# A change to a kernel

A Trainium2 kernel in raw Bass. Each change is traced through the code before it is run; then its result is given, and at the end why.

## The inputs

From the reference program:

~~~python
D_MODEL = 1024
BATCH = 1
SEQ = 256
DEPTH = 1
MEM_LEN = 256
EPS = 1e-6
S5_WIDTH = 512
S5_GROUP = 16
S5_GROUPS = S5_WIDTH // S5_GROUP
S5_STATE = 64
SGU_WIDTH = 1024
SGU_HEADS = 8
SGU_HEAD_DIM = SGU_WIDTH // SGU_HEADS
CHUNK = 128
XATTN_HEADS = 4
XATTN_HEAD_DIM = D_MODEL // XATTN_HEADS
D_FF = ((8 * D_MODEL // 3 + 255) // 256) * 256
OFF_U = S5_WIDTH
OFF_V = OFF_U + SGU_WIDTH
OFF_GA = OFF_V + SGU_WIDTH
OFF_GB = OFF_GA + D_MODEL
IN_COLS = OFF_GB + D_MODEL
DEPTH_2 = 2
HEAD_DIM = 64
NA_HEADS = 8
NA_WIDTH = NA_HEADS * HEAD_DIM
GRID_W = 64
NA_KH_MAX = 8
NA_KW = 16
NA_QCOLS = 16
NA_KCOLS = NA_QCOLS + NA_KW
SW_HEADS = 8
SW_KV_HEADS = 2
SW_GROUP = SW_HEADS // SW_KV_HEADS
SW_WIDTH = SW_HEADS * HEAD_DIM
SW_KV_WIDTH = SW_KV_HEADS * HEAD_DIM
SW_WINDOW = 128
SW_BLOCK = 128
ROT_DIM = HEAD_DIM // 4
ROPE_THETA = 500000.0
OFF_QNA = NA_WIDTH
OFF_KNA = 2 * NA_WIDTH
OFF_VNA = 3 * NA_WIDTH
OFF_QSW = OFF_VNA + SW_WIDTH
OFF_KSW = OFF_QSW + SW_KV_WIDTH
def setup_inputs(seed=0):
    out = dict(first_inputs(seed))
    for name, value in second_inputs(seed + 1).items():
        if name != "x":
            out[name + "_2"] = value
    return out
def setup_inputs(seed=0):
    import zlib
    import numpy as np
    out = dict(_drawn_inputs(seed))
    spreads = {}
    factors = {'mix_norm_g': 4.813,
     's5_lam_re': 64.0,
     's5_lam_im': 25.248,
     's5_log_step': 28.939,
     's5_b_re': 40.496,
     's5_b_im': 40.928,
     's5_c_re': 40.96,
     's5_c_im': 40.208,
     'sgu_ln_g': 8.0,
     'sgu_ln_b': 8.0,
     'sgu_bias': 7.67,
     'xattn_norm_g': 8.0,
     'mem_norm_g': 8.0,
     'ffn_norm_g': 4.039,
     'final_norm_g': 2.759,
     'emb_ln_g_2': 2.87,
     'emb_ln_b_2': 2.811,
     'b_gate_2': 8.0,
     'na_rpb_2': 8.0,
     'sw_sink_2': 8.0,
     'w_branch_na_2': 3.361,
     'w_branch_sw_2': 4.879,
     'w_out_2': 2.759}
    for name, (base, spread) in spreads.items():
        noise = np.random.default_rng([zlib.crc32(name.encode()), seed]).standard_normal(out[name].shape)
        drawn = base * np.exp(spread * noise) if base else spread * noise
        out[name] = __import__('jax').numpy.asarray(drawn.astype(out[name].dtype))
    for name, factor in factors.items():
        out[name] = (out[name] * factor).astype(out[name].dtype)
    return out
~~~

## The kernel

This version passes the check below. Parts that the changes do not touch are left out, as marked.

~~~python
from contextlib import ExitStack
import numpy as np
import concourse.bass as bass
from concourse import mybir
P = 128
TOK = 256
TB = TOK // P
D = 1024
KD = D // P
SLOTS = 7
CHUNK_F = 2048
BANKS = 8
# ... lines 13 to 15 left out
F32 = mybir.dt.float32
F32R = mybir.dt.float32r
I32 = mybir.dt.int32
AX_X = mybir.AxisListType.X
# ... lines 20 to 25 stand in the diff
MOE_CHUNKS = 3 * MOE_PER
CAP = P
OVER = (2 * TOK) // (CAP + 1)
PASSES = MOE_E + OVER + 1
# ... lines 30 to 51 left out
    chunks, after = [], {}
# ... lines 53 to 61 left out
def plan_chunks():
# ... lines 63 to 71 left out
        c += [("k8", f"w_out_{layer}", i) for i in range(4)]
        if layer == 0:
            c += ffn_chunks("dense", FF_STEPS)
# ... lines 75 to 80 stand in the diff
        u.extend((name, i) for i in range(n))
    add("t_x", 4)
# ... lines 83 to 90 stand in the diff
    add("k", 4)
    add("v", 4)
    add("sgu", 4)
    add("pb", 4)
# ... lines 95 to 128 left out
CHUNK_AT = {c: n for n, c in enumerate(CHUNKS)}
UNITS = plan_units()
UNIT_AT = {u: n for n, u in enumerate(UNITS)}
MOE_C0 = CHUNK_AT[("k8", "moe_gate", 0)]
assert len(CHUNKS) % SLOTS == 0 and MOE_C0 % SLOTS == 0 and MOE_CHUNKS % SLOTS == 0 and len(CHUNK_AT) == len(CHUNKS) and len(UNIT_AT) == len(UNITS)
def build(nc, a, out, stop=None):
    with ExitStack() as ctx:
        def sb(name, shape, dt=F32):
            return ctx.enter_context(nc.sbuf_tensor(name, shape, dt))
# ... lines 138 to 141 left out
        ident = sb("ident", [P, P])
        gains = sb("gains", [P, 4, KD])
        s5d = sb("s5d", [P, 4])
# ... lines 145 to 147 left out
        mv = sb("mv", [P, TB, 2])
        ve = sb("ve", [P, TB])
        sd = sb("sd", [P, TB])
        rstd = sb("rstd", [P, TB])
# ... lines 152 to 157 stand in the diff
        rsum = sb("rsum", [P, 2, TB])
        esink = sb("esink", [P, 2, TB])
        rt = sb("rt", [P, 12, TB, 8])
        mask = rt[:, 11, :, :]
# ... lines 162 to 166 left out
        psum = ctx.enter_context(nc.psum_tensor("psum", [P, BANKS, BF], F32))
        with ExitStack() as early:
            def region(name, shape, dt=F32):
                return early.enter_context(nc.sbuf_tensor(name, shape, dt))
            big = region("big", [P, 16384])
            xT = region("xT", [P, KD, TOK])
            memT = region("memT", [P, KD, TOK])
            r_zu = region("r_zu", [P, 2048])
            r_zv = region("r_zv", [P, 2048])
            r_ga = region("r_ga", [P, 2048])
            r_gb = region("r_gb", [P, 2048])
            r_k = region("r_k", [P, 2048])
            r_v = region("r_v", [P, 2048])
            uT = region("uT", [P, 4, TOK])
# ... lines 181 to 194 left out
        e_h = sb("e_h", [P, 2, 256])
        eT_h = sb("eT_h", [P, 2, 2, P], F32R)
        eT_l = sb("eT_l", [P, 2, 2, P], F32R)
        def view(region, lo, size, pat, **kw):
# ... lines 199 to 214 stand in the diff
        gbT = view(r_gb, 0, 2048, "p (k t) -> p k t", t=TOK)
        kT = view(r_k, 0, 2048, "p (k t) -> p k t", t=TOK)
        v_t = view(r_v, 0, 2048, "p (b d) -> p b d", b=TB)
        ygT = memT[:, 0:4, :]
        yaT = memT[:, 4:8, :]
        sbias = yaT.rearrange("p a t -> p (a t)")
        prob = view(r_zv, 0, 1024, "p (n b m) -> p n b m", n=2, b=TB)
        probT = view(r_zv, 1024, 1024, "p (n b l) -> p n b l", n=2, b=TB)
        logit = uT[:, :, :].rearrange("p a t -> p (a t)").rearrange("p (n b m) -> p n b m", n=2, b=TB)
        qT = zuT
        oT = xT
        silu = view(r_zu, 0, 1024, "p (n m) -> p n m", n=2)
        hT = view(r_zu, 1024, 1024, "p (n j t) -> p n j t", n=2, j=2)
        nabias = [view(big, 4096 * m, 4096, "p (h b m) -> p h b m", h=8, b=TB) for m in range(2)]
        bc = view(big, 8192, 7168, "p (n d) -> p n d", d=D)
        swmask = big[:, 15360:15872].rearrange("p (b m) -> p b m", b=TB)
        rope = big[:, 15872:15904].rearrange("p (b c f) -> p b c f", b=TB, c=2)
        wr = big[:, 15904:15968].rearrange("p (k e) -> p k e", e=8)
        before = big[:, 15968:16096]
        iota = big[:, 16096:16224]
        qk_t = view(r_gb, 0, 1536, "p (b d) -> p b d", b=TB)
        rtmp = view(r_zv, 0, 2048, "p (n b m) -> p n b m", n=8, b=TB)
        qnT = view(r_zu, 0, 1024, "p (k t) -> p k t", t=TOK)
        knT = view(r_zu, 1024, 1024, "p (k t) -> p k t", t=TOK)
        v_na = view(r_v, 0, 1024, "p (b d) -> p b d", b=TB)
        onT = view(r_v, 1024, 1024, "p (k t) -> p k t", t=TOK)
        qsT = view(r_k, 0, 1024, "p (k t) -> p k t", t=TOK)
        ksT = r_k[:, 1024:1280]
        v_sw = view(r_k, 1280, 256, "p (b d) -> p b d", b=TB)
        osT = view(memT[:, :, :].rearrange("p a t -> p (a t)"), 0, 1024, "p (k t) -> p k t", t=TOK)
# ... lines 245 to 248 left out
        loads = {n: sem("ld_" + n) for n in (
            "x", "mem", "ident", "gains", "prm", "b", "lnv", "sgu", "sbias", "s5d", "cw", "bgate", "sink",
            "nab", "bc0", "bcn", "consts")}
        dve_step = sem("dve_step")
        scan_step = sem("scan_step")
# ... lines 254 to 262 left out
        cneg_ready = sem("cneg_ready")
# ... lines 264 to 302 left out
        def bank(u):
            return psum[:, UNIT_AT[u] % BANKS, :]
        def open_unit(pe, u):
            n = UNIT_AT[u]
            if n >= BANKS:
                pe.wait_ge(bank_free[n % BANKS], n // BANKS)
        def close_unit(last, u):
            last.then_inc(bank_full[UNIT_AT[u] % BANKS], 1)
        def take_unit(eng, u):
            n = UNIT_AT[u]
            eng.wait_ge(bank_full[n % BANKS], n // BANKS + 1)
        def free_unit(last, u):
            last.then_inc(bank_free[UNIT_AT[u] % BANKS], 1)
        def evacuated(eng, u):
            n = UNIT_AT[u]
            eng.wait_ge(bank_free[n % BANKS], n // BANKS + 1)
        def halves(ap):
            return ap.rearrange("p (b c) -> p b c", b=2)
# ... lines 321 to 360 left out
        def _(pool):
            for q in range(4):
                take_unit(pool, ("y", q))
            for m in range(2):
                pool.dma_start(nabias[m], a["na_bias"][m]).then_inc(loads["nab"], 16)
            for n in range(7):
                pool.dma_start(bc[:, n, :], a["bc"][n:n + 1, :].to_broadcast([P, D])).then_inc(loads["bc0"], 16)
            pool.dma_start(swmask, a["sw_mask"]).then_inc(loads["consts"], 16)
            pool.dma_start(rope, a["rope"]).then_inc(loads["consts"], 16)
            pool.dma_start(wr, a["router"]).then_inc(loads["consts"], 16)
            pool.dma_start(before, a["before"]).then_inc(loads["consts"], 16)
            pool.dma_start(iota, a["iota"]).then_inc(loads["consts"], 16)
            for n in range(4):
                pool.wait_ge(xn_ready, 5 + n // 2)
                pool.dma_start(bc[:, 3 + n, :], a["bc"][7 + n:8 + n, :].to_broadcast([P, D])
                               ).then_inc(loads["bcn"], 16)
        @block.tensor
        def _(pe):
# ... lines 379 to 429 left out
            def attention(name, heads, kd, q_of, k_of, v_of, o_rows, dblocks):
                g0 = head0[name]
                for i in range(heads + 2):
# ... lines 433 to 452 left out
                    if 0 <= i - 2 < heads:
# ... lines 454 to 457 left out
                        r0, rn = o_rows(i - 2)
# ... lines 459 to 467 left out
            def product_gu(b, w, full):
                for j in range(2):
                    for k in range(KD):
                        last = nc.tensor.matmul(psum[:, b, j * TOK:(j + 1) * TOK], w[:, k, j * P:(j + 1) * P],
                                                xT[:, k, :], start=(k == 0), stop=(k == KD - 1))
# ... lines 473 to 503 left out
            pe.wait_ge(loads["ident"], 16)
# ... lines 505 to 508 left out
            evacuated(pe, ("t_x", 3))
            for i in range(2):
                form_a(("xa", i), ("k8", "w_in", i), xT)
# ... lines 512 to 534 stand in the diff
                form_a(("ga", i), ("k8", "w_in", 10 + i), xT)
            for i in range(4):
                form_a(("gb", i), ("k8", "w_in", 14 + i), xT)
            evacuated(pe, ("t_mem", 3))
# ... lines 539 to 543 left out
            pe.wait_ge(loads["sgu"], 16)
            pe.wait_ge(loads["sbias"], 16)
            pe.wait_ge(ones_ready, 1)
            for u in range(4):
                open_unit(pe, ("sgu", u))
                for j in range(2):
                    hd = 2 * u + j
                    for b in range(TB):
                        o = bank(("sgu", u))[:, j * TOK + b * P:j * TOK + (b + 1) * P]
                        nc.tensor.matmul(o, zv[:, b, hd * P:(hd + 1) * P], sguT[:, hd, :], start=True, stop=False)
                        last = nc.tensor.matmul(o, ones[0:1, :], sbias[0:1, hd * P:(hd + 1) * P],
                                                start=False, stop=True)
                close_unit(last, ("sgu", u))
            evacuated(pe, ("sgu", 3))
# ... lines 558 to 574 stand in the diff
            pe.wait_ge(ya_ready, 2)
            for c in range(2):
                form_a4("pa", ("k4", "w_proj_a", c), yaT, 2 * c)
            pe.wait_ge(m_ready, 4)
# ... lines 579 to 582 left out
            evacuated(pe, ("t_xattn", 3))
            for i in range(4):
                form_a(("q", i), ("k8", "w_q", i), xT)
            evacuated(pe, ("q", 3))
            evacuated(pe, ("v", 3))
            attention("x", 4, 2, lambda i, k: qT[:, 2 * i + k, :], lambda i, k: kT[:, 2 * i + k, :],
                      lambda i, j, m: v_t[:, m, (2 * i + j) * P:(2 * i + j + 1) * P], lambda i: (0, P), 2)
            evacuated(pe, ("x_o", 3))
# ... lines 591 to 594 left out
            evacuated(pe, ("t_ffn", 3))
            ffn("ffn", FF_STEPS, UNIT_AT[("t_in0", 0)])
            for m in range(2):
# ... lines 598 to 600 left out
                evacuated(pe, (f"t_in{m}", 3))
                for i in range(5):
                    form_b((f"projb{m}", i), ("k8", f"w_in_{m}", i), xT)
                for i in range(4):
                    form_a((f"qk{m}", i), ("k8", f"w_in_{m}", 5 + i), xT)
                for i in range(4):
                    form_a((f"ga{m}", i), ("k8", f"w_in_{m}", 9 + i), xT)
                pe.wait_ge(qk_roped, m + 1)
                for u in range(3):
                    open_unit(pe, (f"t_sw{m}", u))
# ... lines 611 to 643 left out
            pe.wait_ge(loads["consts"], 80)
# ... lines 645 to 747 left out
        def _(act):
            def load(dst, src, name):
                act.dma_start(dst, src).then_inc(loads[name], 16)
            load(h[:, :, :], a["x"].rearrange("a (b p) d -> p (a b) d", p=P), "x")
            load(x_mem, a["mem"].rearrange("a (b p) d -> p (a b) d", p=P), "mem")
            load(ident[:, :], a["ident"], "ident")
            load(gains[:, :, :], a["gains"], "gains")
            load(pt[:, 0:3, :], a["s5_prm"], "prm")
# ... lines 756 to 761 stand in the diff
            stds = [0]
            def std():
                stds[0] += 1
                act.wait_ge(var_ready, stds[0])
                nc.scalar.activation(sd[:, :], ve[:, :], ACT.Sqrt).then_inc(std_ready, 1)
            def copy_T(u0, dst, gain=None):
                for u in range(4):
                    take_unit(act, (u0, u))
                    for j in range(2):
                        src = bank((u0, u))[:, j * TOK:(j + 1) * TOK]
                        k = 2 * u + j
                        if gain is None:
                            last = nc.scalar.activation(dst[:, k, :], src, ACT.Copy)
                        else:
                            last = nc.scalar.activation(dst[:, k, :], src, ACT.Identity,
                                                        scale=gains[:, gain, k:k + 1])
                    free_unit(last, (u0, u))
            def out_of(u, dst, func):
                take_unit(act, u)
                free_unit(nc.scalar.activation(dst, halves(bank(u)), func), u)
            def attention(name, heads, direct, dst_of, rows_of, dblocks, sink_of=None):
                g0 = head0[name]
                for i in range(heads + 2):
# ... lines 785 to 796 left out
                    if 0 <= i - 1 < heads:
                        u, g = (name + "_t", i - 1), g0 + i - 1
                        take_unit(act, u)
                        last = nc.scalar.activation(probT[:, g % 2, :, :], halves(bank(u)), ACT.Copy)
                        free_unit(last, u)
                    if 0 <= i - 2 < heads:
                        u = (name + "_o", i - 2)
                        take_unit(act, u)
                        r0, rn = rows_of(i - 2)
                        src = bank(u)[r0:r0 + rn, 0:dblocks * TOK]
                        last = nc.scalar.activation(dst_of(i - 2), src if dblocks == 1 else halves(src), ACT.Copy)
                        free_unit(last, u)
# ... lines 809 to 816 left out
            act.wait_ge(loads["gains"], 16)
            copy_T("t_x", xT, 0)
            std()
            copy_T("t_mem", memT, 1)
            for i in range(2):
                out_of(("xa", i), uT[:, 2 * i:2 * i + 2, :], ACT.Copy)
            act.wait_ge(prm_exp, 1)
            nc.scalar.activation(pt[:, 20, :], pt[:, 12, :], ACT.Sin)
            nc.scalar.activation(pt[:, 21, :], pt[:, 12, :], ACT.Sin, scale=0.5).then_inc(sin_ready, 1)
# ... lines 826 to 848 stand in the diff
            for i in range(4):
                out_of(("v", i), v_t[:, :, i * 256:(i + 1) * 256], ACT.Copy)
            act.dma_start(sbias[0:1, :], a["sgu_bias"]).then_inc(loads["sbias"], 16)
            for q in range(4):
                evacuated(act, ("y", q))
                nc.scalar.activation(ygT[:, q, :], ygT[:, q, :], ACT.Gelu_apprx_tanh).then_inc(yg_ready, 1)
            for i in range(2):
                take_unit(act, ("glu", i))
                last = nc.scalar.activation(yaT[:, 2 * i:2 * i + 2, :], halves(bank(("glu", i))), ACT.Sigmoid)
                free_unit(last, ("glu", i))
            std()
            copy_T("t_xattn", xT, 2)
            for i in range(4):
                out_of(("q", i), qT[:, 2 * i:2 * i + 2, :], ACT.Copy)
            attention("x", 4, True, lambda i: oT[:, 2 * i:2 * i + 2, :], lambda i: (0, P), 2)
            std()
            copy_T("t_ffn", xT, 3)
# ... lines 866 to 868 left out
            act.wait_ge(loads["bgate"], 16)
            for m in range(2):
                copy_T(f"t_in{m}", xT)
                for i in range(2):
                    out_of((f"projb{m}", i), v_na[:, :, i * 256:(i + 1) * 256], ACT.Copy)
                for i in range(2):
                    out_of((f"projb{m}", 2 + i), qk_t[:, :, i * 256:(i + 1) * 256], ACT.Copy)
                u = (f"projb{m}", 4)
                take_unit(act, u)
                nc.scalar.activation(qk_t[:, :, 512:640], halves(bank(u))[:, :, 0:128], ACT.Copy)
                last = nc.scalar.activation(v_sw, halves(bank(u))[:, :, 128:256], ACT.Copy)
                free_unit(last, u)
                for i in range(2):
                    out_of((f"qk{m}", i), qnT[:, 2 * i:2 * i + 2, :], ACT.Copy)
                for i in range(2):
                    out_of((f"qk{m}", 2 + i), knT[:, 2 * i:2 * i + 2, :], ACT.Copy)
                def gates(name, dst, col0):
                    for i in range(4):
                        take_unit(act, (name, i))
# ... lines 888 to 913 left out
            def move_xe(n):
                act.wait_ge(gathered, n)
                nc.scalar.activation(xe_h[:, :, :].rearrange("p (b k) m -> p b (k m)", b=2), psum[:, 6:8, :],
                                     ACT.Copy).then_inc(xe_high, 1)
            def move_pickT(n):
                act.wait_ge(pickT_full, n)
                nc.scalar.activation(pickT[:, :, :], halves(psum[:, 3, 0:TOK]), ACT.Copy).then_inc(pickT_ready, 1)
            def high_part(p, n):
                act.wait_ge(slot_full[n % SLOTS], p * (16 * MOE_CHUNKS // SLOTS)
                            + 16 * (MOE_C0 // SLOTS + n // SLOTS + 1))
                nc.scalar.activation(w_h[:, n % SPLITS, :], ring[:, n % SLOTS, :], ACT.Copy).then_inc(w_high, 1)
# ... lines 925 to 932 left out
            with act.Fori(0, n_pass) as p:
                for n in range(-1, len(chunks)):
                    if n >= 0:
                        for what, s in after.get(n, []):
# ... lines 937 to 940 left out
                            else:
                                act.wait_ge(hT_full, p * MOE_PER + (s + 1))
                                nc.scalar.activation(eT_h[:, s % 2, :, :],
                                                     halves(psum[:, 2, 256 * (s % 2):256 * (s % 2) + 256]),
                                                     ACT.Copy).then_inc(hT_high, 1)
# ... lines 946 to 951 left out
                nc.scalar.activation(o_h[:, :, :], psum[:, 4:6, :], ACT.Copy).then_inc(oe_high, 1)
# ... lines 953 to 959 left out
        def _(dve):
            V = nc.vector
            steps = [0]
            def link(ins):
                steps[0] += 1
                ins.then_inc(dve_step, 1)
                dve.wait_ge(dve_step, steps[0])
            norms = [0]
            def stats(src, rms, eps):
# ... lines 969 to 976 left out
                if rms:
                    link(V.tensor_tensor(msq[:, :], mv[:, :, 0], mv[:, :, 0], ALU.mult))
                    link(V.tensor_tensor(msq[:, :], msq[:, :], mv[:, :, 1], ALU.add))
                    V.tensor_scalar(ve[:, :], msq[:, :], eps, None, ALU.add).then_inc(var_ready, 1)
# ... lines 981 to 1064 left out
            dve.wait_ge(loads["x"], 16)
            stats(h, True, EPS)
            scaled(xn, h, xn_ready)
            dve.wait_ge(loads["mem"], 16)
            stats(x_mem, True, EPS)
            scaled(n_mem, x_mem, memn_ready)
            row = lambda n: pt[:, n, :]
            LR, LI, LS, STEP, X, KF, R, H, KI, ER = range(10)
            ANG, KA, MAG, NR, ARE, AIM, CRE, CIM, T1, T2 = 12, 10, 11, 13, 14, 15, 16, 17, 18, 19
            SN, SH = 20, 21
            magic = 1.5 * 2.0 ** 23
            def exp_of(dst, src):
                link(V.tensor_scalar(row(X), row(src), -87.0, 88.0, ALU.max, ALU.min))
                link(V.tensor_scalar(row(KF), row(X), 1.4426950408889634, magic, ALU.mult, ALU.add))
                link(V.tensor_scalar(row(KF), row(KF), magic, None, ALU.subtract))
                link(V.scalar_tensor_tensor(row(R), row(KF), -0.693359375, row(X), ALU.mult, ALU.add))
                link(V.scalar_tensor_tensor(row(R), row(KF), 2.12194440e-4, row(R), ALU.mult, ALU.add))
                link(V.tensor_scalar(row(H), row(R), 1.0 / 5040, None, ALU.mult))
                for c in (1.0 / 720, 1.0 / 120, 1.0 / 24, 1.0 / 6, 0.5, 1.0):
                    link(V.scalar_tensor_tensor(row(H), row(H), c, row(R), ALU.add, ALU.mult))
                link(V.tensor_scalar(row(KI).bitcast(I32), row(KF), 127.0, 2.0 ** 23, ALU.add, ALU.mult))
                link(V.scalar_tensor_tensor(row(dst), row(H), 1.0, row(KI), ALU.add, ALU.mult))
            dve.wait_ge(loads["prm"], 16)
            exp_of(STEP, LS)
            link(V.tensor_tensor(row(MAG), row(LR), row(STEP), ALU.mult))
            exp_of(ER, MAG)
            link(V.tensor_tensor(row(ANG), row(LI), row(STEP), ALU.mult))
            link(V.tensor_scalar(row(KA), row(ANG), 1.0 / (2 * np.pi), magic, ALU.mult, ALU.add))
            link(V.tensor_scalar(row(KA), row(KA), magic, None, ALU.subtract))
            c1 = 6.28125
            c2 = float(np.float32(np.floor((2 * np.pi - c1) * 2 ** 21) / 2 ** 21))
            c3 = float(2 * np.pi - c1 - c2)
# ... lines 1097 to 1112 stand in the diff
            link(V.tensor_tensor(row(MAG), row(T1), row(T2), ALU.add))
            link(V.reciprocal(row(MAG), row(MAG)))
            V.tensor_tensor(row(T1), row(NR), row(LR), ALU.mult)
            V.tensor_tensor(row(T2), row(AIM), row(LI), ALU.mult)
            V.tensor_tensor(row(CRE), row(AIM), row(LR), ALU.mult)
            link(V.tensor_tensor(row(CIM), row(NR), row(LI), ALU.mult))
            V.tensor_tensor(row(T1), row(T1), row(T2), ALU.add)
            link(V.tensor_tensor(row(CIM), row(CRE), row(CIM), ALU.subtract))
            V.tensor_tensor(row(CRE), row(T1), row(MAG), ALU.mult)
            link(V.tensor_tensor(row(CIM), row(CIM), row(MAG), ALU.mult))
# ... lines 1123 to 1136 stand in the diff
            for b in range(TB):
                last = V.tensor_scalar(zv[:, b, :], zv[:, b, :], mv[:, b, 0:1], rstd[:, b:b + 1],
                                       ALU.subtract, ALU.mult)
            link(last)
            for b in range(TB):
                last = V.tensor_tensor(zv[:, b, :], zv[:, b, :], ln_v[:, 0, :], ALU.mult)
            link(last)
# ... lines 1144 to 1174 stand in the diff
                zs = zuT[:, 2 * u:2 * u + 2, :]
                last = V.tensor_tensor(zs, zs, halves(bank(("sgu", u))), ALU.mult)
                free_unit(last, ("sgu", u))
            evacuated(dve, ("gb", 3))
            for i in range(4):
                take_unit(dve, ("pb", i))
                gs = gbT[:, 2 * i:2 * i + 2, :]
                last = V.tensor_tensor(gs, gs, halves(bank(("pb", i))), ALU.mult)
                free_unit(last, ("pb", i))
# ... lines 1184 to 1191 stand in the diff
                ys = yaT[:, 2 * i:2 * i + 2, :]
                V.tensor_tensor(ys, ys, ygT[:, 2 * i:2 * i + 2, :], ALU.mult).then_inc(ya_ready, 1)
            def merge(name, first):
                for i in range(4):
                    take_unit(dve, (name, i))
                    gs = gaT[:, 2 * i:2 * i + 2, :]
                    last = V.tensor_tensor(gs, gs, halves(bank((name, i))), ALU.mult)
                    free_unit(last, (name, i))
                    evacuated(dve, (name, i))
# ... lines 1201 to 1204 left out
            evacuated(dve, ("out", 3))
# ... lines 1206 to 1210 left out
            evacuated(dve, ("xo", 3))
# ... lines 1212 to 1215 left out
            dve.wait_ge(loads["bc0"], 16 * 7)
# ... lines 1217 to 1223 left out
            dve.wait_ge(loads["nab"], 32)
            dve.wait_ge(loads["consts"], 80)
            dve.wait_ge(loads["sink"], 16)
            for m in range(2):
                evacuated(dve, (f"projb{m}", 4))
# ... lines 1229 to 1261 left out
                if m == 1:
                    dve.wait_ge(loads["bcn"], 16 * 4)
# ... lines 1264 to 1287 left out
            V.tensor_tensor(rt[:, 7, :, 0:1], v2, v1, ALU.subtract).then_inc(rexp_in, 1)
# ... lines 1289 to 1329 left out
            def move_xe(n):
                dve.wait_ge(xe_high, n)
                V.tensor_tensor(xe_l[:, :, :].rearrange("p (b k) m -> p b (k m)", b=2), psum[:, 6:8, :],
                                xe_h[:, :, :].rearrange("p (b k) m -> p b (k m)", b=2).bitcast(F32),
                                ALU.subtract).then_inc(xe_split, 1)
            V.tensor_copy(h_h[:, :, :], h[:, :, :]).then_inc(h_high, 1)
            dve.wait_ge(h_high, 1)
            V.tensor_tensor(h_l[:, :, :], h[:, :, :], h_h[:, :, :].bitcast(F32), ALU.subtract).then_inc(h_split, 1)
            def low_part(p, n):
                dve.wait_ge(w_high, p * MOE_CHUNKS + (n + 1))
                V.tensor_tensor(w_l[:, n % SPLITS, :], ring[:, n % SLOTS, :], w_h[:, n % SPLITS, :].bitcast(F32),
                                ALU.subtract).then_inc(w_split, 1)
# ... lines 1342 to 1353 left out
            with dve.Fori(0, n_pass) as p:
                for n in range(-1, len(chunks)):
                    for what, s in after.get(n, []):
# ... lines 1357 to 1364 left out
                        else:
                            dve.wait_ge(hT_high, p * MOE_PER + (s + 1))
                            V.tensor_tensor(eT_l[:, s % 2, :, :],
                                            halves(psum[:, 2, 256 * (s % 2):256 * (s % 2) + 256]),
                                            eT_h[:, s % 2, :, :].bitcast(F32), ALU.subtract).then_inc(hT_moved, 1)
# ... lines 1370 to 1374 left out
                V.tensor_tensor(o_l[:, :, :], psum[:, 4:6, :], o_h[:, :, :].bitcast(F32),
                                ALU.subtract).then_inc(oe_split, 1)
# ... lines 1377 to 1382 left out
            dve.wait_ge(loads["bcn"], 16 * 4)
            dve.wait_ge(y_added, n_pass * 4 + 4)
            layer_norm(ysum, bc[:, 5, :], bc[:, 6, :], LN_EPS).then_inc(out_ready, 1)
def weight_stream(w):
    out = np.empty((len(CHUNKS), P, CHUNK_F), np.float32)
    for n, (kind, name, i) in enumerate(CHUNKS):
        m = w[name]
        if m.ndim == 3:
            per = MOE_PER
# ... lines 1392 to 1409 left out
def layout(i):
    f = {k: np.asarray(v) for k, v in i.items()}
    per = pair_heads()
# ... lines 1413 to 1428 left out
    def states(v):
# ... lines 1430 to 1432 left out
    s5_c = np.zeros((P, 2, BLK, 2, S5_C), np.float32)
# ... lines 1434 to 1477 left out
~~~

## The check

Each version is built for the chip and then run in the instruction-level simulator with its race detector on. The run must end, and the outputs must be finite and agree with the reference within bounds. A version can fail by a data race, a semaphore race, a deadlock, NaN or inf, wrong values, a read of memory that it has not written, or a refusal by the build. The simulator fills memory that was never written with NaN and refuses most reads of bytes that still belong to an earlier tile.

## Change 1, to the kernel above

~~~diff
--- before.py
+++ after.py
@@ -20,6 +20,8 @@
 S5_G, S5_P, S5_C = 32, 64, 16
 PAIRS = S5_G // 2
 BLK = 2 * PAIRS
+SPAN = 2
+SCAN = TOK // SPAN
 FF_STEPS = 2816 // 256
 MOE_E = 8
 MOE_PER = 3584 // 256
@@ -75,6 +77,8 @@
     for e in range(MOE_E):
         c += moe_chunks(e)
     return c
+def bu_block(u):
+    return 8 * (u // 4) + u % 4
 def plan_units():
     u = []
     def add(name, n):
@@ -83,8 +87,9 @@
     add("t_mem", 4)
     add("xa", 2)
     add("zv", 4)
-    add("t_b", 4)
-    add("bu", BLK)
+    add("t_b", 8)
+    add("bu", BLK // 2)
+    add("kmat", 1)
     add("zu", 4)
     add("ga", 4)
     add("gb", 4)
@@ -152,6 +157,7 @@
         msq = sb("msq", [P, TB])
         lam_a = sb("lam_a", [P, 2, 2, BLK])
         scan_t = sb("scan_t", [P, 3, 2, BLK])
+        kmat = sb("kmat", [P, 2, 4, 32])
         mx = sb("mx", [P, 2, TB])
         negm = sb("negm", [P, 2, TB])
         ssum = sb("ssum", [P, 2, TB])
@@ -199,16 +205,18 @@
             return region[:, lo:lo + size].rearrange(pat, **kw)
         x_mem = view(big, 0, 2048, "p (b d) -> p b d", b=TB)
         n_mem = view(big, 2048, 2048, "p (b d) -> p b d", b=TB)
-        states = big[:, :].rearrange("p (t r k) -> p t r k", r=2, k=BLK)
+        states = view(big, 0, SCAN * 2 * BLK, "p (t r k) -> p t r k", r=2, k=BLK)
         xn = view(r_gb, 0, 2048, "p (b d) -> p b d", b=TB)
         ln_v = view(r_k, 0, 2048, "p (a d) -> p a d", a=2)
         b_raw = view(r_zu, 0, 1024, "p (r k c) -> p r k c", r=2, k=BLK)
         pt = view(r_zu, 1024, 1024, "p (n k) -> p n k", k=BLK)
         b_tmp = view(r_v, 0, 1024, "p (r k c) -> p r k c", r=2, k=BLK)
-        b_wide = view(r_ga, 0, 2048, "p (r k g c) -> p r k g c", r=2, k=BLK, g=2)
-        b_wide_f = r_ga
-        bT = view(r_v, 0, 2048, "p (n m) -> p n m", m=P)
-        cw = xT[:, :, :].rearrange("p a t -> p (a t)").rearrange("p (r k m) -> p r k m", r=2, k=BLK)
+        b_wide_f = [r_ga[:, :], big[:, 8192:10240]]
+        b_wide = [w.rearrange("p (r k g c) -> p r k g c", r=2, k=BLK, g=2) for w in b_wide_f]
+        bT = [w.rearrange("p (n m) -> p n m", m=P) for w in (r_v[:, :], big[:, 10240:12288])]
+        cw = view(big, 12288, 2048, "p (r k m) -> p r k m", r=2, k=BLK)
+        cw_lam = view(big, 14336, 2048, "p (r k m) -> p r k m", r=2, k=BLK)
+        c_tmp = view(r_zu, 0, 1024, "p (k m) -> p k m", k=BLK)
         zuT = view(r_zu, 0, 2048, "p (k t) -> p k t", t=TOK)
         zv = view(r_zv, 0, 2048, "p (b d) -> p b d", b=TB)
         gaT = view(r_ga, 0, 2048, "p (k t) -> p k t", t=TOK)
@@ -512,23 +520,39 @@
             for i in range(4):
                 form_b(("zv", i), ("k8", "w_in", 2 + i), xT)
             pe.wait_ge(bwide_ready, 1)
-            for u in range(4):
+            for u in range(8):
                 open_unit(pe, ("t_b", u))
                 for j in range(4):
+                    n = 4 * (u % 4) + j
                     last = nc.tensor.transpose(bank(("t_b", u))[:, j * P:(j + 1) * P],
-                                               b_wide_f[:, (4 * u + j) * P:(4 * u + j + 1) * P], ident[:, :])
+                                               b_wide_f[u // 4][:, n * P:(n + 1) * P], ident[:, :])
                 close_unit(last, ("t_b", u))
-            evacuated(pe, ("t_b", 3))
+            evacuated(pe, ("t_b", 7))
             evacuated(pe, ("xa", 1))
-            for blk in range(BLK):
-                pair = blk % PAIRS
-                r0 = 32 * (pair % 4)
-                open_unit(pe, ("bu", blk))
-                for r in range(2):
-                    last = nc.tensor.matmul(bank(("bu", blk))[:, r * TOK:(r + 1) * TOK],
-                                            bT[r0:r0 + 32, r * 8 + blk // 4, :],
-                                            uT[r0:r0 + 32, pair // 4, :], start=True, stop=True)
-                close_unit(last, ("bu", blk))
+            for u in range(BLK // 2):
+                open_unit(pe, ("bu", u))
+                for j in range(2):
+                    blk = bu_block(u) + 4 * j
+                    pair = blk % PAIRS
+                    r0 = 32 * (pair % 4)
+                    ch = uT[r0:r0 + 32, pair // 4, :]
+                    earlier, later = (ch[:, 0::2], ch[:, 1::2]) if blk < PAIRS else (ch[:, ::-2], ch[:, 254::-2])
+                    for r in range(2):
+                        o = bank(("bu", u))[:, (2 * j + r) * SCAN:(2 * j + r + 1) * SCAN]
+                        nc.tensor.matmul(o, bT[1][r0:r0 + 32, r * 8 + blk // 4, :], earlier, start=True, stop=False)
+                        last = nc.tensor.matmul(o, bT[0][r0:r0 + 32, r * 8 + blk // 4, :], later,
+                                                start=False, stop=True)
+                close_unit(last, ("bu", u))
+            pe.wait_ge(cneg_ready, 1)
+            open_unit(pe, ("kmat", 0))
+            for d in range(2):
+                for pair in range(PAIRS):
+                    i, q = pair % 4, pair // 4
+                    for r in range(2):
+                        last = nc.tensor.matmul(bank(("kmat", 0))[32 * i:32 * i + 32, (4 * d + q) * 32:(4 * d + q + 1) * 32],
+                                                b_wide[0][:, r, d * PAIRS + pair, :, :].rearrange("p g c -> p (g c)"),
+                                                cw[:, r, d * PAIRS + pair, :], start=(r == 0), stop=(r == 1))
+            close_unit(last, ("kmat", 0))
             for i in range(4):
                 form_a(("zu", i), ("k8", "w_in", 6 + i), xT)
             for i in range(4):
@@ -558,17 +582,24 @@
             for i in range(4):
                 form_a(("pb", i), ("k8", "w_proj_b", i), zuT)
             pe.wait_ge(scan_done, 1)
-            pe.wait_ge(cneg_ready, 1)
+            evacuated(pe, ("kmat", 0))
             for q in range(4):
                 open_unit(pe, ("y", q))
                 for i in range(4):
-                    pair = 4 * q + i
-                    for n in range(4):
-                        d, r = n // 2, n % 2
-                        blk = d * PAIRS + pair
-                        rhs = states[:, :, r, blk] if d == 0 else states[:, ::-1, r, blk]
-                        last = nc.tensor.matmul(bank(("y", q))[32 * i:32 * i + 32, 0:TOK],
-                                                cw[:, r, blk, :], rhs, start=(n == 0), stop=(n == 3))
+                    fwd, bwd = 4 * q + i, PAIRS + 4 * q + i
+                    rows = slice(32 * i, 32 * i + 32)
+                    for odd in range(2):
+                        o = bank(("y", q))[rows, odd * SCAN:(odd + 1) * SCAN]
+                        nc.tensor.matmul(o, kmat[rows, odd, q, :], uT[rows, q, odd::2], start=True, stop=False)
+                        for r in range(2):
+                            if odd:
+                                nc.tensor.matmul(o, cw[:, r, fwd, :], states[:, :, r, fwd], start=False, stop=False)
+                                last = nc.tensor.matmul(o[:, 0:SCAN - 1], cw_lam[:, r, bwd, :],
+                                                        states[:, SCAN - 2::-1, r, bwd], start=False, stop=(r == 1))
+                            else:
+                                nc.tensor.matmul(o, cw[:, r, bwd, :], states[:, ::-1, r, bwd], start=False, stop=False)
+                                last = nc.tensor.matmul(o[:, 1:SCAN], cw_lam[:, r, fwd, :],
+                                                        states[:, 0:SCAN - 1, r, fwd], start=False, stop=(r == 1))
                 close_unit(last, ("y", q))
             pe.wait_ge(yg_ready, 4)
             form_a4("glu", ("k4", "s5_w_glu", 0), ygT, 0)
@@ -756,6 +787,7 @@
             load(b_raw, a["s5_b"], "b")
             load(ln_v, a["sgu_ln"].rearrange("(o a) d -> o a d", o=1).to_broadcast([P, 2, D]), "lnv")
             load(sguT[:, :, :], a["sgu_w"], "sgu")
+            load(cw, a["s5_c"], "cw")
             load(s5d[:, :], a["s5_d"], "s5d")
             load(bgate[:, :, :], a["b_gate"], "bgate")
             load(sink[:, :, :], a["sink"].rearrange("(o a) d -> o a d", o=1).to_broadcast([P, 2, 8]), "sink")
@@ -826,23 +858,27 @@
             for i in range(4):
                 out_of(("zv", i), zv[:, :, i * 256:(i + 1) * 256], ACT.Gelu_apprx_tanh)
             std()
-            for u in range(4):
+            for u in range(8):
                 take_unit(act, ("t_b", u))
-                last = nc.scalar.activation(bT[:, 4 * u:4 * u + 4, :],
+                n = 4 * (u % 4)
+                last = nc.scalar.activation(bT[u // 4][:, n:n + 4, :],
                                             bank(("t_b", u)).rearrange("p (n m) -> p n m", m=P), ACT.Copy)
                 free_unit(last, ("t_b", u))
-            for blk in range(0, BLK, 2):
-                take_unit(act, ("bu", blk))
-                dst = states[:, :, :, blk] if blk < PAIRS else states[:, ::-1, :, blk]
-                last = nc.scalar.activation(dst.rearrange("p t r -> p r t"), halves(bank(("bu", blk))), ACT.Copy)
-                free_unit(last, ("bu", blk))
+            for u in range(0, BLK // 2, 2):
+                take_unit(act, ("bu", u))
+                last = nc.scalar.activation(states[:, :, :, bu_block(u):bu_block(u) + 5:4].rearrange("p t r k -> p k r t"),
+                                            bank(("bu", u)).rearrange("p (k r t) -> p k r t", k=2, r=2), ACT.Copy)
+                free_unit(last, ("bu", u))
+            take_unit(act, ("kmat", 0))
+            last = nc.scalar.activation(kmat[:, :, :, :].rearrange("p d q m -> p (d q m)"),
+                                        bank(("kmat", 0))[:, 0:256], ACT.Copy)
+            free_unit(last, ("kmat", 0))
             for i in range(4):
                 out_of(("zu", i), zuT[:, 2 * i:2 * i + 2, :], ACT.Gelu_apprx_tanh)
             for i in range(4):
                 out_of(("ga", i), gaT[:, 2 * i:2 * i + 2, :], ACT.Sigmoid)
             for i in range(4):
                 out_of(("gb", i), gbT[:, 2 * i:2 * i + 2, :], ACT.Sigmoid)
-            act.dma_start(cw, a["s5_c"]).then_inc(loads["cw"], 16)
             act.wait_ge(zvn_ready, 1)
             for i in range(4):
                 out_of(("k", i), kT[:, 2 * i:2 * i + 2, :], ACT.Copy)
@@ -1097,16 +1133,20 @@
             for c in (c1, c2, c3):
                 link(V.scalar_tensor_tensor(row(ANG), row(KA), -c, row(ANG), ALU.mult, ALU.add))
             V.tensor_scalar(row(ANG), row(ANG), -3.1415925, 3.1415925, ALU.max, ALU.min).then_inc(prm_exp, 1)
-            link(V.memset(b_wide_f[:, :], 0.0))
+            for w in b_wide_f:
+                last = V.memset(w, 0.0)
+            link(last)
             dve.wait_ge(sin_ready, 1)
             link(V.tensor_tensor(row(SH), row(SH), row(SH), ALU.mult))
             link(V.tensor_scalar(row(SH), row(SH), -2.0, 1.0, ALU.mult, ALU.add))
             V.tensor_tensor(row(ARE), row(ER), row(SH), ALU.mult)
             link(V.tensor_tensor(row(AIM), row(ER), row(SN), ALU.mult))
+            V.tensor_tensor(row(T1), row(ARE), row(ARE), ALU.mult)
+            link(V.tensor_tensor(row(T2), row(AIM), row(AIM), ALU.mult))
             for r in range(2):
-                V.tensor_copy(lam_a[:, 0, r, :], row(ARE))
-            V.tensor_scalar(lam_a[:, 1, 1, :], row(AIM), -1.0, None, ALU.mult)
-            V.tensor_copy(lam_a[:, 1, 0, :], row(AIM))
+                V.tensor_tensor(lam_a[:, 0, r, :], row(T1), row(T2), ALU.subtract)
+            V.scalar_tensor_tensor(lam_a[:, 1, 0, :], row(ARE), 2.0, row(AIM), ALU.mult, ALU.mult)
+            V.scalar_tensor_tensor(lam_a[:, 1, 1, :], row(ARE), -2.0, row(AIM), ALU.mult, ALU.mult)
             link(V.tensor_scalar(row(NR), row(ARE), -1.0, None, ALU.add))
             V.tensor_tensor(row(T1), row(LR), row(LR), ALU.mult)
             link(V.tensor_tensor(row(T2), row(LI), row(LI), ALU.mult))
@@ -1123,14 +1163,31 @@
             dve.wait_ge(loads["b"], 16)
             cre = row(CRE).unsqueeze(2).to_broadcast([P, BLK, S5_C])
             cim = row(CIM).unsqueeze(2).to_broadcast([P, BLK, S5_C])
-            for out_r, (r0, r1, op) in enumerate(((0, 1, ALU.subtract), (1, 0, ALU.add))):
-                V.tensor_tensor(b_tmp[:, 0], b_raw[:, r0], cre, ALU.mult)
-                link(V.tensor_tensor(b_tmp[:, 1], b_raw[:, r1], cim, ALU.mult))
-                for g in range(2):
-                    rows = slice(64 * g, 64 * g + 64)
-                    last = V.tensor_tensor(b_wide[rows, out_r, :, g, :], b_tmp[rows, 0], b_tmp[rows, 1], op)
-                link(last)
+            for n in range(2):
+                for out_r, (r0, r1, op) in enumerate(((0, 1, ALU.subtract), (1, 0, ALU.add))):
+                    V.tensor_tensor(b_tmp[:, 0], b_raw[:, r0], cre, ALU.mult)
+                    link(V.tensor_tensor(b_tmp[:, 1], b_raw[:, r1], cim, ALU.mult))
+                    for g in range(2):
+                        rows = slice(64 * g, 64 * g + 64)
+                        last = V.tensor_tensor(b_wide[n][rows, out_r, :, g, :], b_tmp[rows, 0], b_tmp[rows, 1], op)
+                    link(last)
+                if n == 0:
+                    V.tensor_tensor(row(T1), row(CRE), row(ARE), ALU.mult)
+                    V.tensor_tensor(row(T2), row(CIM), row(AIM), ALU.mult)
+                    V.tensor_tensor(row(MAG), row(CRE), row(AIM), ALU.mult)
+                    link(V.tensor_tensor(row(CIM), row(CIM), row(ARE), ALU.mult))
+                    V.tensor_tensor(row(CRE), row(T1), row(T2), ALU.subtract)
+                    link(V.tensor_tensor(row(CIM), row(CIM), row(MAG), ALU.add))
             V.memset(msq[:, :], 0.0).then_inc(bwide_ready, 1)
+            dve.wait_ge(loads["cw"], 16)
+            link(V.tensor_scalar(cw[:, 1], cw[:, 1], -1.0, None, ALU.mult))
+            lam_re = row(ARE).unsqueeze(2).to_broadcast([P, BLK, 32])
+            lam_im = row(AIM).unsqueeze(2).to_broadcast([P, BLK, 32])
+            for r, (one, other, op) in enumerate(((0, 1, ALU.add), (1, 0, ALU.subtract))):
+                V.tensor_tensor(cw_lam[:, r], cw[:, one], lam_re, ALU.mult)
+                link(V.tensor_tensor(c_tmp, cw[:, other], lam_im, ALU.mult))
+                link(V.tensor_tensor(cw_lam[:, r], cw_lam[:, r], c_tmp, op))
+            V.memset(msq[:, :], 0.0).then_inc(cneg_ready, 1)
             evacuated(dve, ("zv", 3))
             stats(zv, False, EPS)
             dve.wait_ge(loads["lnv"], 16)
@@ -1144,31 +1201,32 @@
             for b in range(TB):
                 last = V.tensor_tensor(zv[:, b, :], zv[:, b, :], ln_v[:, 1, :], ALU.add)
             last.then_inc(zvn_ready, 1)
-            for blk in range(1, BLK, 2):
-                take_unit(dve, ("bu", blk))
-                dst = states[:, :, :, blk] if blk < PAIRS else states[:, ::-1, :, blk]
-                last = V.tensor_copy(dst.rearrange("p t r -> p r t"), halves(bank(("bu", blk))))
-                free_unit(last, ("bu", blk))
-            evacuated(dve, ("bu", BLK - 1))
-            evacuated(dve, ("bu", BLK - 2))
-            per = 5
-            ops = 4
-            with dve.Fori(0, (TOK - 1) // per) as t:
+            for u in range(1, BLK // 2, 2):
+                take_unit(dve, ("bu", u))
+                last = V.tensor_copy(states[:, :, :, bu_block(u):bu_block(u) + 5:4].rearrange("p t r k -> p k r t"),
+                                     bank(("bu", u)).rearrange("p (k r t) -> p k r t", k=2, r=2))
+                free_unit(last, ("bu", u))
+            evacuated(dve, ("bu", BLK // 2 - 1))
+            evacuated(dve, ("bu", BLK // 2 - 2))
+            ops = 3
+            def scan_at(prev, cur, done):
+                V.tensor_tensor(scan_t[:, 0:2, :, :], prev.to_broadcast([P, 2, 2, BLK]), lam_a[:, :, :, :],
+                                ALU.mult).then_inc(scan_step, 1)
+                dve.wait_ge(scan_step, done + 1)
+                V.tensor_tensor(scan_t[:, 2], scan_t[:, 0], scan_t[:, 1, ::-1, :], ALU.add).then_inc(scan_step, 1)
+                dve.wait_ge(scan_step, done + 2)
+                cur = cur.rearrange("p a r k -> p (a r) k")
+                V.tensor_tensor(cur, scan_t[:, 2], cur, ALU.add).then_inc(scan_step, 1)
+                dve.wait_ge(scan_step, done + 3)
+            per = 6
+            turns = (SCAN - 1) // per
+            with dve.Fori(0, turns) as t:
                 for j in range(per):
-                    def at(o):
-                        return states[:, bass.ds(t * per + (j + o), 1), :, :].rearrange("p a r k -> p (a r) k")
-                    prev, cur = at(0), at(1)
-                    done = t * (ops * per) + ops * j
-                    V.tensor_tensor(scan_t[:, 0], prev, lam_a[:, 0], ALU.mult).then_inc(scan_step, 1)
-                    V.tensor_tensor(scan_t[:, 1, ::-1, :], prev, lam_a[:, 1], ALU.mult).then_inc(scan_step, 1)
-                    dve.wait_ge(scan_step, done + 1)
-                    V.tensor_tensor(scan_t[:, 2], scan_t[:, 0], cur, ALU.add).then_inc(scan_step, 1)
-                    dve.wait_ge(scan_step, done + 3)
-                    V.tensor_tensor(cur, scan_t[:, 2], scan_t[:, 1], ALU.add).then_inc(scan_step, 1)
-                    dve.wait_ge(scan_step, done + 4)
+                    scan_at(states[:, bass.ds(t * per + j, 1), :, :], states[:, bass.ds(t * per + (j + 1), 1), :, :],
+                            t * (ops * per) + ops * j)
+            for m in range(turns * per + 1, SCAN):
+                scan_at(states[:, m - 1:m, :, :], states[:, m:m + 1, :, :], ops * (m - 1))
             V.memset(msq[:, :], 0.0).then_inc(scan_done, 1)
-            dve.wait_ge(loads["cw"], 16)
-            V.tensor_scalar(cw[:, 1], cw[:, 1], -1.0, None, ALU.mult).then_inc(cneg_ready, 1)
             evacuated(dve, ("zu", 3))
             for u in range(4):
                 take_unit(dve, ("sgu", u))
@@ -1184,8 +1242,10 @@
             dve.wait_ge(loads["s5d"], 16)
             for q in range(4):
                 take_unit(dve, ("y", q))
-                last = V.scalar_tensor_tensor(ygT[:, q, :], uT[:, q, :], s5d[:, q:q + 1],
-                                              bank(("y", q))[:, 0:TOK], ALU.mult, ALU.add)
+                last = V.scalar_tensor_tensor(ygT[:, q, :].rearrange("p (j e) -> p j e", e=2),
+                                              uT[:, q, :].rearrange("p (j e) -> p j e", e=2), s5d[:, q:q + 1],
+                                              bank(("y", q))[:, 0:TOK].rearrange("p (e j) -> p j e", e=2),
+                                              ALU.mult, ALU.add)
                 free_unit(last, ("y", q))
             for i in range(2):
                 evacuated(dve, ("glu", i))
~~~

### Trace

**Step 1. Hunks, in order.**
- Constants: `SPAN = 2`, `SCAN = 128`; `bu_block(u)`.
- `plan_units`: `t_b` 4→8, `bu` 32→16, new `kmat` 1; all later unit numbers move by −11, so their banks move.
- `sb("kmat", [P, 2, 4, 32])`: 1024 bytes per partition.
- Views: `states` shrinks to big[0:8192]; second `b_wide` at 8192, second `bT` at 10240, `cw` at 12288 (out of `xT`), `cw_lam` at 14336, `c_tmp` over r_zu[0:1024].
- PE: eight `t_b` units, 16 `bu` units with two-matmul groups, `kmat` unit after `cneg_ready`, new `y` groups.
- ACT: `cw` load moved to the start; `t_b`, `bu`, `kmat` evacuations.
- DVE: two memsets, lambda squared, two passes over B, `cw_lam`, earlier `cneg_ready`, a 127-step scan with 3 increments each.
- DVE `y` evacuation: interleaves two halves.

**Step 2. Block cover.** `bu_block(u)` gives 0..3, 8..11, 16..19, 24..27; with `+ 4 * j` all 32 blocks occur once. At u=15 the slice is 27:32:4, blocks 27 and 31. Both blocks of a unit lie on the same side of PAIRS and have the same `r0`.

**Step 3. PSUM groups in `bu`.** A bank holds four 128-column groups. Each group is `start=True` then `stop=True` before the next opens. The Trainium skill's PSUM page says `first_mm` clears bits, not data, over the bank and quadrants; earlier groups are already finished, so nothing is lost. Could different row tiles meet in one bank? Inside a unit `r0` is constant because `blk` and `blk + 4` agree mod 4. Neighbouring units are in other banks, and unit u+8 waits on `bank_free`.

**Step 4. Values of `bu`.** Forward: bT[1] (lambda·B) on columns 0,2,..., bT[0] on 1,3,...; state m is x at time 2m+1. Backward: `ch[:, ::-2]` is 255,253,...,1 and `ch[:, 254::-2]` is 254,...,0; state m is x at time 254−2m. Each has 128 columns. Is bT[1] really lambda·B? After n=0, T1=CRE·ARE, T2=CIM·AIM, MAG=CRE·AIM, CIM=CIM·ARE (linked), then CRE=T1−T2 and CIM=CIM+MAG, linked. That is the complex product, and `cre`/`cim` are views that reread the rows. MAG takes the old CRE, as CRE is written after the link.

**Step 5. Scan.** `lam_a[:, 0]` is a²−b², `[1,0]` is 2ab, `[1,1]` is −2ab. The product with the broadcast `prev` gives scan_t[1] = (re·2ab, −im·2ab); `::-1` puts −im·2ab on the real row. Correct. T1 and T2 are completed by the `link` on T2 and are overwritten only after the linked NR. Counts: j=0, t=0 waits 1, 2, 3; a middle turn t=10, j=0 begins at 180 = 60 steps × 3; the last turn t=20, j=5 has done 360+15=375 and ends at 378. The tail is m=127 with done 3·126=378, ending at 381. Every read follows its wait; `evacuated` on bu 15 and 14 covers both engines' state writes.

**Step 6. `y` values.** Even t=2j: kmat[odd=0] (forward C·B) on u at 2j, backward `states[:, ::-1]` giving m=127−j, time 2j, and `o[:, 1:SCAN]` from forward m=j−1 through `cw_lam`. Odd t=2j+1: kmat with d=1, forward state j, and backward `states[:, SCAN - 2::-1]`, m=126−j, time 2j+2, for 127 columns. All terms are present once. `cw_lam`: with cw1=−Cim, row 0 is cw0·re+cw1·im and row 1 is cw1·re−cw0·im, matching C·lambda. `kmat` contracts states with B as lhsT, giving [in, out], which is the layout the `y` lhsT needs.

**Step 7. `y` groups in PSUM.** Each quadrant's odd=0 group ends before odd=1 clears bits. The full-width kmat matmul comes first, so the 127-column matmuls add onto set bits. The kmat matmul sits on rows 32i..32i+31, the others on all 128. Could two row tiles write one bank together? The kmat matmuls for i and for i+1 are different row tiles, but each writes only output partitions 32i..32i+31, so they write different quadrants of the bank. The `sgu` code likewise mixes `ones[0:1, :]` with 128-row matmuls in one bank. The skill names a collision for different row tiles of one tiling mode; these two shapes, 32 rows against 128, are not of one tiling mode.

**Step 8. `kmat` unit.** Output columns (4d+q)·32 fill 0..255 on four quadrants, each r pair closed in turn; ACT reads exactly 0:256. `evacuated(pe, ("kmat", 0))` precedes `y`.

**Step 9. Overlays.** `c_tmp` overwrites `b_raw` after its last linked reads. Rows of `pt` are read until `cneg_ready`; `zuT` is written by ACT after `zu`, which PE issues after `pe.wait_ge(cneg_ready, 1)`. `gaT` overwrites b_wide[0] after kmat. `v_t` overwrites bT[0] after `bu`; b_tmp's last read precedes `bwide_ready`. `x_mem` and `n_mem` lie in 0:4096, below the new views; states overwrite them after t_mem's transposes. The pool's loads over big wait for all four `y` units, so `cw` and `cw_lam` have been read.

**Step 10. Deadlock.** Assuming `t_x`, `t_mem`, `xa`, `zv` come to 14, t_b is 14..21, bu 22..37, kmat 38. DVE needs zv 3 and `std` from ACT; ACT does `std` before t_b, and `cneg_ready` comes before DVE's wait on zv, with no dependence on t_b. bu 9 needs bu 1 from DVE, which waits on nothing later. kmat needs bu 8 from ACT, already passable. The early `cw` load has `loads["cw"]` reaching 16 with no prior user of those bytes. No cycle.

**Step 11. Legality and space.** State copies have three free dims (2, 2, 128). The scan's first operand is a step-0 dim over 64 contiguous elements. The `y` evacuation has one PSUM input. Both SBUF inputs start at partition 0, or at the same 64 in the B loop. The SBUF total cannot be formed because allocation lines are left out; growth is 1 KiB. Printed big items (132 KiB early regions, a ring that seems 56 KiB) leave the budget rather tight, which is a residual risk. Some of the fixed banks of the later stages and of their link to unit numbers are left out as well.

**Step 12. Weighing.** No printed line gives a race, stall or wrong term. The riskiest access is `c_tmp`/`pt` against `zuT`, closed by `pe.wait_ge(cneg_ready, 1)` before the `zu` products. What remains is space and unseen bank assumptions. The forecast is a pass.

Verdict before the run: it passes the check (chance of passing: 83 in 100).

### Result

The version passed the check.

## Why change 1 passed

A near version failed with a data race:

~~~text
PsumBankConflict: PSUM bank conflict (core 0): PE WRITE(psum) and the earlier PE WRITE(psum) both use PSUM bank 6, partitions 0-31, and nothing orders them: the earlier instruction is PE instruction #164 and engine PE is only synchronized with PE instructions through #160. PSUM collision: two Tensor Engine matmuls from different row tiles (stationary operands at SBUF partitions 0 and 32, tiling mode 32x128) write the same PSUM bank quadrant (partitions 0-127 and 0-127) without ordering. The PE array runs different row tiles of one tiling mode concurrently; on trn2 this is NRT error 1004 (PSUM_COLLISION) at 4 or more fp32 columns per matmul and silently wrong sums at 1-2 columns.
[cut]
~~~

From that version to this one:

~~~diff
--- before.py
+++ after.py
@@ -78,4 +78,6 @@
         c += moe_chunks(e)
     return c
+def bu_block(u):
+    return 8 * (u // 4) + u % 4
 def plan_units():
     u = []
@@ -531,5 +533,5 @@
                 open_unit(pe, ("bu", u))
                 for j in range(2):
-                    blk = 2 * u + j
+                    blk = bu_block(u) + 4 * j
                     pair = blk % PAIRS
                     r0 = 32 * (pair % 4)
@@ -865,5 +867,5 @@
             for u in range(0, BLK // 2, 2):
                 take_unit(act, ("bu", u))
-                last = nc.scalar.activation(states[:, :, :, 2 * u:2 * u + 2].rearrange("p t r k -> p k r t"),
+                last = nc.scalar.activation(states[:, :, :, bu_block(u):bu_block(u) + 5:4].rearrange("p t r k -> p k r t"),
                                             bank(("bu", u)).rearrange("p (k r t) -> p k r t", k=2, r=2), ACT.Copy)
                 free_unit(last, ("bu", u))
@@ -1202,5 +1204,5 @@
             for u in range(1, BLK // 2, 2):
                 take_unit(dve, ("bu", u))
-                last = V.tensor_copy(states[:, :, :, 2 * u:2 * u + 2].rearrange("p t r k -> p k r t"),
+                last = V.tensor_copy(states[:, :, :, bu_block(u):bu_block(u) + 5:4].rearrange("p t r k -> p k r t"),
                                      bank(("bu", u)).rearrange("p (k r t) -> p k r t", k=2, r=2))
                 free_unit(last, ("bu", u))
~~~

The easiest place to break is the `bu` bank, which now holds products of two blocks. The block index sets `r0 = 32 * (pair % 4)`, the row tile of both `bT` and `uT`. With `blk = bu_block(u) + 4 * j` the two blocks of a unit agree mod 4: blocks 0 and 4 in unit 0, both at `r0` 0; blocks 27 and 31 in unit 15, both at 96. All eight matmuls of a bank use one row tile.

The near version had `blk = 2 * u + j`, so unit 0 held blocks 0 and 1, at rows 0 and 32. Units `t_x`, `t_mem`, `xa`, `zv` and `t_b` take 22 numbers, so `bu` 0 is unit 22, in bank 6. That is the bank in the message, with its stationary operands at partitions 0 and 32. The pair is likely the last matmul of `j` 0 and one of `j` 1. Reuse of a bank by `bu` 8 waits on `bank_free`.

The rule that row tiles of one tiling mode must not write one bank × quadrant unordered comes from the message and the Trainium skill's PSUM page alike. The slice `bu_block(u):bu_block(u) + 5:4` puts the two blocks in their own states.

The trace in hindsight. The forecast was right. Step 3 decided it: "`blk` and `blk + 4` agree mod 4", with Step 2 showing that all 32 blocks are covered once. Recounted: `kmat` at unit 38, `bu` at 22 to 37, the last loop turn ending at 378 and the scan at 381 agree with the code. Step 12 ranked `c_tmp` and `pt` against `zuT` as riskiest, though the near version failed in the `bu` banks that Step 3 had closed. Step 11 left SBUF space open, resting on left-out allocations, and Steps 11 and 12 left the unseen bank assumptions open; the pass settles both for this build. Step 7's mix of 32-row and 128-row matmuls raised no report in the simulator; on a chip it is not run.

To carry over. When several small-K matmuls are packed into one PSUM bank, compute the start partition of each stationary operand and check that no two different row tiles of one tiling mode write the same bank and quadrant without a wait or an explicit drain between them.
